# A change to a kernel

A Trainium2 kernel in raw Bass. Each change is traced through the code before it is run; then its result is given, and at the end why.

## The inputs

From the reference program:

~~~python
D_MODEL = 1024
BATCH = 1
SEQ = 1024
DEPTH = 1
DEC_BATCH = 1
DEC_SEQ = 32
PAST_LEN = 256
CHUNK = 64
HEAD_DIM = 64
A_HEADS = D_MODEL // (2 * HEAD_DIM)
A_KV_HEADS = max(1, A_HEADS // 4)
WINDOW = 128
A_PREV_CHUNKS = -(-WINDOW // CHUNK)
A_ROWS = A_PREV_CHUNKS * CHUNK
B_HEADS = D_MODEL // (2 * HEAD_DIM)
B_PREV_CHUNKS = 8
B_ROWS = B_PREV_CHUNKS * CHUNK
REL_CLIP = 128
ROT_DIM = HEAD_DIM // 4
ROPE_THETA = 500000.0
N_GROUPS = 4
EXPERTS_PER_GROUP = 8
TOP_K = 2
EXPERT_FF = D_MODEL // 4
RMS_EPS = 1e-6
MASK_VALUE = -1e30
A_Q = A_HEADS * HEAD_DIM
A_KV = A_KV_HEADS * HEAD_DIM
B_W = B_HEADS * HEAD_DIM
IN_SPLITS = (A_Q, A_Q + A_KV, A_Q + 2 * A_KV, A_Q + 2 * A_KV + B_W, A_Q + 2 * A_KV + 2 * B_W)
IN_WIDTH = A_Q + 2 * A_KV + 3 * B_W
MIX_WIDTH = A_Q + B_W
kernel_name = 'hymba_swa_sink_chunkband_hmoe_step'
~~~

The reference program's inputs, by name, type and shape:

~~~text
x_prompt: float32 [1, 1024, 1024]
x_sample: float32 [1, 32, 1024]
cache_a_k: float32 [1, 1, 128, 2, 64]
cache_a_v: float32 [1, 1, 128, 2, 64]
cache_b_k: float32 [1, 1, 256, 8, 64]
cache_b_v: float32 [1, 1, 256, 8, 64]
norm1: float32 [1, 1024]
w_in: float32 [1, 1024, 2304]
q_norm_a: float32 [1, 64]
k_norm_a: float32 [1, 64]
q_norm_b: float32 [1, 64]
k_norm_b: float32 [1, 64]
sinks_a: float32 [1, 8]
rel_bias_b: float32 [1, 8, 257]
out_norm_a: float32 [1, 512]
out_norm_b: float32 [1, 512]
w_out: float32 [1, 1024, 1024]
norm2: float32 [1, 1024]
w_router_group: float32 [1, 1024, 4]
b_router_group: float32 [1, 4]
w_router_expert: float32 [1, 4, 1024, 8]
b_router_expert: float32 [1, 4, 8]
w_gate: float32 [1, 4, 8, 1024, 256]
w_up: float32 [1, 4, 8, 1024, 256]
w_down: float32 [1, 4, 8, 256, 1024]
~~~

## The kernel

This version passes the check below. Parts that the changes do not touch are left out, as marked.

~~~python
import numpy as np
import concourse.bass as bass
from concourse import mybir
from contextlib import ExitStack
F32 = mybir.dt.float32
BF16 = mybir.dt.bfloat16
I32 = mybir.dt.int32
ALU = mybir.AluOpType
ACT = mybir.ActivationFunctionType
AXX = mybir.AxisListType.X
D = 1024
P = 128
KD = D // P
SEQ, DEC = 1024, 32
NT = SEQ // P + 1
ROWS = NT * P
HD = 64
HEADS = 8
CACHE_A, CACHE_B = 128, 256
EPS = 1e-6
NG, NE, FF = 4, 32, 256
NR = NG + NE
NBLOCK = 48
NINFO = NBLOCK + 3
KW = 5 * P
EW = 2 * KD * FF + 2 * D
W_PART = ((0, KD * FF), (KD * FF, 2 * KD * FF), (2 * KD * FF, EW))
FAR = 1 << 20
BIG = 1e30
CHUNK = (512, 256, 512, 512, 512)
Z_BANK = (0, 1, 2, 3, 1)
CHUNK_AT = (0, 4096, 6144, 10240, 14336)
class Chain:
    def __init__(self, eng, sem):
        self.eng, self.sem, self.base, self.k, self.i, self.per = eng, sem, 0, 0, None, 0
    def enter(self, i, per):
        self.i, self.per, self.k, self.base = i, per, 0, self.base + self.k
    def leave(self, times):
        assert self.k == self.per, (self.k, self.per)
        self.base, self.k, self.i = self.base + times * self.per, 0, None
    def link(self, ins):
        ins.then_inc(self.sem, 1)
        self.k += 1
        v = self.base + self.k
        v = v if self.i is None else self.i * self.per + v
        self.eng.wait_ge(self.sem, v)
def tile_keys(t):
    if t == NT - 1:
        return ([(ROWS, CACHE_A), (SEQ, DEC)], [(ROWS, CACHE_B), (SEQ, DEC)])
    a, b = max(0, t - 1), max(0, t - 4)
    return ([(a * P, (t + 1 - a) * P)], [(b * P, (t + 1 - b) * P)])
def build(nc, d, o):
    ctx = ExitStack()
    with ctx:
        def sem(name):
            return ctx.enter_context(nc.semaphore(name))
        arena = ctx.enter_context(nc.sbuf_tensor("arena", [P, 52700], F32))
        ps = ctx.enter_context(nc.psum_tensor("ps", [P, 8 * 512], F32))
        top = [0]
        def place(n, at=None):
            a = top[0] if at is None else at
            if at is None:
                top[0] += n
            assert a + n <= 52700, (a, n)
            return arena[:, a:a + n]
# ... lines 66 to 69 left out
        sinks = place(HEADS)
# ... lines 71 to 75 left out
        negm = place(2 * 16).rearrange("p (b c) -> p b c", b=2)
        mx = place(2)
        psum_e = place(2 * 16).rearrange("p (b c) -> p b c", b=2)
        esink = place(HEADS)
        rden = place(16)
# ... lines 81 to 87 left out
        qt = place(NT * D).rearrange("p (t g c) -> p t g c", t=NT, g=8)
        row = qt.rearrange("p t g c -> p t (g c)")
# ... lines 90 to 92 left out
        KC = ROWS + CACHE_B
        ktb = place(4 * KC).rearrange("p (g c) -> p g c", g=4)
        KCA = ROWS + CACHE_A
        kta = place(KCA)
# ... lines 97 to 129 left out
        def rt(n):
            return place(NT * n).rearrange("p (t c) -> p t c", t=NT)
        gmx, gsum, gp, idx, v1, v2, e12 = (rt(1) for _ in range(7))
        w12 = rt(2)
# ... lines 134 to 153 left out
        dtop = [free_from]
        def dplace(n):
            dtop[0] += n
            return place(n, dtop[0] - n)
        wx = [dplace(EW) for _ in range(4)][::-1]
        assert rtop <= free_from + 2 * EW
        xg = dplace(4 * D).rearrange("p (b c) -> p b c", b=4)
        xgt = dplace(2 * D).rearrange("p (b k c) -> p b k c", b=2, k=KD)
        yb = dplace(4 * D).rearrange("p (b c) -> p b c", b=4)
        sil = dplace(FF).rearrange("p (b c) -> p b c", b=2)
        hd = dplace(FF).rearrange("p (b c) -> p b c", b=2)
        hdt = dplace(FF).rearrange("p (b c) -> p b c", b=2)
        def bank(n, a=0, b=512):
            return ps[:, n * 512 + a:n * 512 + b]
        o_ps = bank(5)
        SCORES_AT = (0, 512)
        h2d = nc.dram_tensor("h2_rows", [ROWS, D], F32).ap()
        s_const = sem("constants_loaded")
        s_win = [sem(f"w_in{c}_loaded") for c in range(5)]
        s_xt = [sem(f"xt{j}_loaded") for j in range(2)]
        s_xr = [sem(f"xrow{j}_loaded") for j in range(2)]
        s_cache = sem("caches_loaded")
        s_mask = sem("masks_loaded")
        s_bload = sem("bias_loaded")
        s_cload = sem("stage_c_weights_loaded")
        s_xc = [sem(f"residual{j}_loaded") for j in range(2)]
        s_rload = sem("routing_constants_loaded")
        s_xg = sem("xt_scaled")
        s_eps = sem("eps_ready")
        s_ss26 = sem("head_squares_summed")
        s_rs26 = sem("head_rstd_ready")
        s_ssx = sem("x_squares_summed")
        s_rsx = sem("x_rstd_ready")
        s_z = sem("z_chunks_made")
        s_zev = sem("z_chunks_copied")
        s_zn = sem("z_normed")
        s_tr = sem("z_transposed")
        s_tea = sem("transposes_copied_by_act")
        s_tev = sem("transposes_copied_by_dve")
        s_qk = sem("scores_made")
        s_sp = sem("scores_biased")
        s_p = sem("probs_ready")
        s_pt = sem("probs_transposed")
        s_ptv = sem("probs_t_copied_by_dve")
        s_pta = sem("probs_t_copied_by_act")
        s_pv = sem("heads_summed")
        s_es = sem("sinks_exp")
        s_nsk = sem("sinks_shifted")
        s_on = sem("mixer_out_divided")
        s_so = sem("mixer_squares_summed")
        s_og = sem("mixer_out_normed")
        s_t1 = sem("mixer_out_transposed")
        s_ota = sem("ot_copied_by_act")
        s_otv = sem("ot_copied_by_dve")
        s_op = sem("out_projected")
# ... lines 209 to 231 left out
        s_x2o = sem("residual_stored")
        s_w = [[sem(f"expert{j}_{part}_loaded") for part in ("half0", "half1", "down")] for j in range(4)]
        s_g = [sem(f"rows_gathered{j}") for j in range(4)]
        s_gi = sem("indices_copied")
# ... lines 236 to 238 left out
        s_xv = sem("rows_t_copied_by_dve")
        s_gu = sem("gate_up_made")
        s_sil = sem("silu_ready")
        s_h = sem("hidden_ready")
        s_ht = sem("hidden_transposed")
        s_hta = sem("hidden_t_copied")
        s_y = sem("expert_out_made")
        s_ya = sem("expert_out_copied_by_act")
        s_yv = sem("expert_out_copied_by_dve")
        s_add = sem("expert_out_added")
        s_kv = sem("states_stored")
        s_dve = sem("dve_own")
        s_act = sem("act_own")
        s_pool = sem("pool_own")
        C_TR, C_H = 5, 3
        units = [(t, m, h) for t in range(NT) for h in range(HEADS) for m in (0, 1)]
        NU = len(units)
        def unit_info(u):
            t, m, h = units[u]
            segs = tile_keys(t)[m]
            tiles, c = [], 0
            for col, n in segs:
                for k in range(0, n, P):
                    tiles.append((c + k, (col + k) // P, min(P, n - k)))
                c += n
            return t, m, h, segs, tiles, c
        def stat_at(m, h):
            return h // 4 * 8 + m * 4 + h % 4
        def first_bias(t, m):
            if t == NT - 1:
                return 0 if m == 0 else 2 * P
            return ((1 - min(t, 1)) if m == 0 else (4 - min(t, 4))) * P
        def pieces(do, u):
            for t in (u // 16 - 2, u // 16 - 1):
                if 0 <= t < NT:
                    do(t, u - 16 * (t + 1))
        block = ctx.enter_context(nc.Block())
        @block.sync
        def _(sp_):
            def load_x(t, j):
                sp_.dma_start(xt[:, j], d["xT"][t]).then_inc(s_xt[j], 16)
                sp_.dma_start(xr[:, j], d["x"][t]).then_inc(s_xr[j], 16)
            load_x(0, 0)
# ... lines 282 to 299 left out
            sp_.wait_ge(s_zev, 5 + 5 * NT)
            sp_.dma_start(o["kb_p"], ktb[:, :, SEQ - 512:SEQ]).then_inc(s_kv, 16)
            sp_.dma_start(o["ka_p"], kta[:, SEQ - P:SEQ]).then_inc(s_kv, 16)
            sp_.dma_start(o["vb_p"], vb[:, 4:8, :]).then_inc(s_kv, 16)
            sp_.dma_start(o["va_p"], va[:, 7, :]).then_inc(s_kv, 16)
            sp_.dma_start(o["kb_s"], ktb[:, :, SEQ:SEQ + DEC]).then_inc(s_kv, 16)
            sp_.dma_start(o["ka_s"], kta[:, SEQ:SEQ + DEC]).then_inc(s_kv, 16)
            sp_.dma_start(o["vb_s"], vb[0:DEC, 8, :]).then_inc(s_kv, 16)
            sp_.dma_start(o["va_s"], va[0:DEC, 8, :]).then_inc(s_kv, 16)
            def store_rows(t):
                sp_.wait_ge(s_x2, 2 * (t + 1))
                sp_.dma_start(o["y"][t * P:(t + 1) * P, :], row[:, t]).then_inc(s_x2o, 16)
                sp_.wait_ge(s_h2, t + 1)
                sp_.dma_start(h2d[t * P:(t + 1) * P, :], h2[:, t % 2]).then_inc(s_h2o[t % 2], 16)
            for t in range(NT):
# ... lines 315 to 317 left out
                if t >= 1:
                    store_rows(t - 1)
            sp_.wait_ge(s_pv, NU)
            sp_.wait_ge(s_kv, 16 * 8)
            for dst, name in ((c_tri32, "tri32"), (c_steps, "steps"), (c_block, "block"), (c_iota, "iota")):
                sp_.dma_start(dst, d[name].partition_broadcast(P)).then_inc(s_rload, 16)
            for dst, name in ((c_valid, "valid"), (c_far, "far"), (c_token, "token"), (tri, "tri"), (ones, "ones")):
                sp_.dma_start(dst, d[name]).then_inc(s_rload, 16)
            sp_.dma_start(c_row, d["row"].partition_broadcast(P)).then_inc(s_rload, 16)
            sp_.dma_start(c_part, d["part"]).then_inc(s_rload, 16)
            store_rows(NT - 1)
            sp_.wait_ge(s_ctl, 1)
            nb = sp_.value_load(ctl[0:1, NINFO:NINFO + 1], min_val=17, max_val=NBLOCK)
            with sp_.Fori(0, NBLOCK // 4) as i:
                for j in range(4):
                    with sp_.If(i * 4 + j < nb):
# ... lines 334 to 338 left out
                        for part, (c0, c1) in enumerate(W_PART):
                            sp_.dma_start(wx[j][:, c0:c1], d["wexp"][bass.ds(e, 1), :, c0:c1].rearrange("a p c -> p (a c)")
                                          ).then_inc(s_w[j][part], 16)
        @block.gpsimd
        def _(pool):
# ... lines 344 to 346 left out
            def scale_x(wait, j):
                pool.wait_ge(s_xt[j], wait)
                nc.gpsimd.tensor_tensor(xt[:, j], xt[:, j], gain, ALU.mult).then_inc(s_xg, 1)
            scale_x(16, 0)
            with pool.Fori(0, 4) as i:
                scale_x(i * 16 + 16, 1)
                scale_x(i * 16 + 32, 0)
            pool.wait_ge(s_pv, NU)
            pool.wait_ge(s_rv, NT)
            pool.wait_ge(s_h2o[0], 16 * 5)
# ... lines 357 to 366 left out
            def gather(b, j):
                chain.link(nc.gpsimd.tensor_copy(gidx[:, j:j + 1], slot_token[:, bass.ds(b, 1)]))
                pool.sem_inc(s_gi, 1)
                pool.indirect_dma_start(
                    out=xg[:, j], out_offset=None, in_=h2d,
                    in_offset=bass.IndirectOffsetOnAxis(ap=gidx[:, j:j + 1], axis=0),
                    bounds_check=row_bound, oob_is_err=False).then_inc(s_g[j], 16)
            for b in range(3):
                gather(b, b)
            with pool.Fori(0, NBLOCK // 4) as i:
                chain.enter(i, 8)
                for j in range(4):
                    b = i * 4 + j
                    with pool.If(b < nb):
# ... lines 381 to 387 left out
                        pool.indirect_dma_start(
                            out=o["y"], out_offset=bass.IndirectOffsetOnAxis(ap=sidx[:, j % 2:j % 2 + 1], axis=0),
                            in_=yb[:, j], in_offset=None, bounds_check=row_bound,
                            oob_is_err=False, compute_op=ALU.add).then_inc(s_add, 16)
            added = pool.value_load(ctl[0:1, NINFO + 1:NINFO + 2], min_val=16, max_val=16 * (NBLOCK + 4))
            pool.wait_ge(s_add, added)
            pool.wait_ge(s_kv, 16 * 8)
        @block.scalar
        def _(act):
            for c in range(5):
                act.dma_start(w_in[:, CHUNK_AT[c]:CHUNK_AT[c] + KD * CHUNK[c]],
                              d["w_in"][:, CHUNK_AT[c]:CHUNK_AT[c] + KD * CHUNK[c]]).then_inc(s_win[c], 16)
                if c == 0:
# ... lines 401 to 403 left out
                    act.dma_start(rope, d["rope"]).then_inc(s_const, 16)
                    act.dma_start(sinks, d["sinks"].partition_broadcast(P)).then_inc(s_const, 16)
                    act.dma_start(rbias, d["rbias"].partition_broadcast(P)).then_inc(s_const, 16)
            act.dma_start(maska, d["maska"]).then_inc(s_mask, 16)
            act.dma_start(maskb, d["maskb"]).then_inc(s_mask, 16)
            act.dma_start(ktb[:, :, ROWS:], d["ckb"]).then_inc(s_cache, 16)
            act.dma_start(kta[:, ROWS:], d["cka"]).then_inc(s_cache, 16)
            act.dma_start(vb[:, NT:, :], d["cvb"]).then_inc(s_cache, 16)
            act.dma_start(va[:, NT, :], d["cva"]).then_inc(s_cache, 16)
# ... lines 413 to 415 left out
            def rstd(out, ms):
                chain.link(nc.scalar.activation(out, ms, ACT.Ln, bias=eps))
                return nc.scalar.activation(out, out, ACT.Exp, scale=-0.5)
# ... lines 419 to 421 left out
            def square_x(wait, sq1, j):
                act.wait_ge(s_xr[j], wait)
                nc.scalar.activation(xr[:, j], xr[:, j], ACT.Square, scale=D ** -0.5,
                                     accum_out=ssx[:, j:j + 1]).then_inc(s_ssx, 5)
                act.wait_ge(s_ssx, sq1)
                rstd(rsx[:, j:j + 1], ssx[:, j:j + 1]).then_inc(s_rsx, 1)
# ... lines 428 to 440 left out
            def heads_rstd(t1):
                act.wait_ge(s_ss26, t1)
                rstd(rs26, ss26).then_inc(s_rs26, 1)
            def transposes_out(t4, tt, col):
                act.wait_ge(s_tr, t4 + C_TR + 1)
                q = qt[:, tt, 0:4, :] if isinstance(tt, int) else qt[:, bass.ds(tt, 1), 0:4, :].rearrange("p a g c -> p (a g) c")
                nc.scalar.activation(q, bank(5).rearrange("p (g c) -> p g c", g=4), ACT.Copy,
                                     scale=HD ** -0.5).then_inc(s_tea, 1)
                act.wait_ge(s_tr, t4 + C_TR + 2)
                nc.scalar.activation(ktb[:, :, bass.ds(col, P)], bank(6).rearrange("p (g c) -> p g c", g=4),
                                     ACT.Copy).then_inc(s_tea, 1)
# ... lines 452 to 463 left out
            def copy_pt(u):
                _, _, _, _, tiles, _ = unit_info(u)
                cut = (len(tiles) + 1) // 2
                act.wait_ge(s_pt, u + 1)
                rest = tiles[cut:]
                if not rest:
                    act.sem_inc(s_pta, 1)
                    return
                if u >= 2:
                    act.wait_ge(s_pv, u - 1)
                c0 = cut * P
                full = [x for x in rest if x[2] == P]
                ins = None
                if full:
                    c1 = c0 + len(full) * P
                    ins = nc.scalar.activation(pt[:, u % 2, c0:c1], bank(4, 0, c1 - c0), ACT.Copy)
                    c0 = c1
                if len(full) < len(rest):
                    n = rest[-1][2]
                    ins = nc.scalar.activation(pt[0:n, u % 2, c0:c0 + P], bank(4, len(full) * P, len(full) * P + P)[0:n],
                                               ACT.Copy)
                ins.then_inc(s_pta, 1)
            def squares_out(t):
                act.wait_ge(s_on, 2 * (t + 1))
                if t >= 1:
                    act.wait_ge(s_og, 2 * t)
                for m in range(2):
                    ins = nc.scalar.activation(junk[:, 512 * m:512 * m + 512], row[:, t, 512 * m:512 * m + 512], ACT.Square,
                                               scale=512 ** -0.5, accum_out=sso[:, m:m + 1])
                chain.link(ins)
                rstd(rso, sso).then_inc(s_so, 1)
            def act_pieces(t, g):
                if g == 6:
                    act.wait_ge(s_t1, 2 * t + 1)
                    nc.scalar.activation(ot[:, 0:4], bank(6).rearrange("p (g c) -> p g c", g=4), ACT.Copy).then_inc(s_ota, 1)
                if g == 15:
                    act.wait_ge(s_x2, 2 * (t + 1))
                    chain.link(nc.scalar.activation(junk, row[:, t], ACT.Square, scale=D ** -0.5, accum_out=ss2))
                    rstd(rs2, ss2).then_inc(s_s2, 1)
                if g == 18:
                    act.wait_ge(s_t2, 2 * t + 1)
                    nc.scalar.activation(h2t[:, 0:4], bank(6).rearrange("p (g c) -> p g c", g=4), ACT.Copy).then_inc(s_h2a, 1)
            for u in range(NU):
                t, m, h, segs, tiles, width = unit_info(u)
                k = u % 16
                if u >= 3:
                    copy_pt(u - 3)
                act.wait_ge(s_sp, u + 1)
                c = stat_at(m, h)
                nc.scalar.activation(sp[:, u % 4, 0:width], sp[:, u % 4, 0:width], ACT.Exp,
                                     bias=negm[:, t % 2, c:c + 1], accum_out=psum_e[:, t % 2, c:c + 1]).then_inc(s_p, 1)
                if k % 8 == 7:
                    half = k // 8
                    act.wait_ge(s_nsk, 2 * t + half + 1)
                    part = esink[:, 4 * half:4 * half + 4]
                    nc.scalar.activation(part, part, ACT.Exp).then_inc(s_es, 1)
                if k == 3 and t >= 1:
                    squares_out(t - 1)
                pieces(act_pieces, u)
            for u in range(NU - 3, NU):
                copy_pt(u)
            squares_out(NT - 1)
            for u in range(NU, NU + 22):
                pieces(act_pieces, u)
            for n, (t0, t1) in enumerate(((0, NT - 1), (NT - 1, NT))):
                act.wait_ge(s_gx, n + 1)
                nc.scalar.activation(gex[:, t0:t1], gex[:, t0:t1], ACT.Exp).then_inc(s_gxe, 1)
                act.wait_ge(s_v12, n + 1)
                nc.scalar.activation(e12[:, t0:t1], e12[:, t0:t1], ACT.Exp).then_inc(s_v12e, 1)
            act.sem_inc(s_ya, 1)
# ... lines 534 to 536 left out
            def rows_t_out(b3, jj):
                act.wait_ge(s_bx, b3)
                nc.scalar.activation(xgt[:, jj, 0:4], bank(2).rearrange("p (g c) -> p g c", g=4), ACT.Copy).then_inc(s_xa, 1)
            def hidden_t_out(made, f):
                act.wait_ge(s_ht, made)
                nc.scalar.activation(hdt[:, f], bank((4, 7)[f], 0, P), ACT.Copy).then_inc(s_hta, 1)
# ... lines 543 to 558 left out
        def _(dve):
# ... lines 560 to 563 left out
            def norm_z(t5, tt, t1, j):
# ... lines 565 to 569 left out
                link(nc.vector.tensor_reduce(ss26, sqh, AXX, ALU.add))
                nc.vector.tensor_scalar(ss26, ss26, 1.0 / HD, None, ALU.mult).then_inc(s_ss26, 1)
                dve.wait_ge(s_rs26, t1)
                link(nc.vector.tensor_tensor(sqh, zh, rs26.unsqueeze(2).broadcast_to([P, 26, HD]), ALU.mult))
# ... lines 574 to 577 left out
                rp = rope[:, tt, :] if isinstance(tt, int) else rope[:, bass.ds(tt, 1), :].rearrange("p a c -> p (a c)")
                cos = rp[:, 0:8].unsqueeze(1).broadcast_to([P, 10, 8])
                sin = rp[:, 8:16].unsqueeze(1).broadcast_to([P, 10, 8])
                x1, x2 = zh[:, 0:10, 0:8], zh[:, 0:10, 8:16]
                tmp = sqh[:, 0:10]
                nc.vector.tensor_tensor(tmp[:, :, 0:8], x1, cos, ALU.mult)
                nc.vector.tensor_tensor(tmp[:, :, 8:16], x2, sin, ALU.mult)
                nc.vector.tensor_tensor(tmp[:, :, 16:24], x2, cos, ALU.mult)
                link(nc.vector.tensor_tensor(tmp[:, :, 24:32], x1, sin, ALU.mult))
                nc.vector.tensor_tensor(x1, tmp[:, :, 0:8], tmp[:, :, 8:16], ALU.subtract)
                nc.vector.tensor_tensor(x2, tmp[:, :, 16:24], tmp[:, :, 24:32], ALU.add).then_inc(s_zn, 1)
            def transposes_out(t4, tt, col):
                dve.wait_ge(s_tr, t4 + C_TR + 3)
                q = qt[:, tt, 4:8, :] if isinstance(tt, int) else qt[:, bass.ds(tt, 1), 4:8, :].rearrange("p a g c -> p (a g) c")
                nc.vector.tensor_scalar(q, bank(7).rearrange("p (g c) -> p g c", g=4), HD ** -0.5, None,
                                        ALU.mult).then_inc(s_tev, 1)
                dve.wait_ge(s_tr, t4 + C_TR + 4)
                nc.vector.tensor_copy(kta[:, bass.ds(col, P)], bank(4, 0, P)).then_inc(s_tev, 1)
            norm_z(0, 0, 1, 0)
            with dve.Fori(0, 4) as i:
# ... lines 598 to 605 left out
            def copy_pt(u):
                _, _, _, _, tiles, _ = unit_info(u)
                cut = (len(tiles) + 1) // 2
                dve.wait_ge(s_pt, u + 1)
                if u >= 2:
                    dve.wait_ge(s_pv, u - 1)
                full = [x for x in tiles[:cut] if x[2] == P]
                assert len(full) == cut
                nc.vector.tensor_copy(pt[:, u % 2, 0:cut * P], bank(3, 0, cut * P)).then_inc(s_ptv, 1)
            def reciprocals(t, half):
                dve.wait_ge(s_p, 16 * t + 8 * (half + 1))
                dve.wait_ge(s_es, 2 * t + half + 1)
                s8 = psum_e[:, t % 2, 8 * half:8 * half + 8]
                r8 = rden[:, 8 * half:8 * half + 8]
                nc.vector.tensor_copy(r8[:, 4:8], s8[:, 4:8])
                link(nc.vector.tensor_tensor(r8[:, 0:4], s8[:, 0:4], esink[:, 4 * half:4 * half + 4], ALU.add))
                link(nc.vector.reciprocal(r8, r8))
            def divide(t, half):
                dve.wait_ge(s_pv, 16 * t + 8 * (half + 1))
                for m in range(2):
                    a, c = 512 * m + 256 * half, 8 * half + 4 * m
                    ins = nc.vector.tensor_tensor(row[:, t, a:a + 256].rearrange("p (h c) -> p h c", c=HD),
                                                  o_ps[:, 256 * m:256 * m + 256].rearrange("p (h c) -> p h c", c=HD),
                                                  rden[:, c:c + 4].unsqueeze(2).broadcast_to([P, 4, HD]), ALU.mult)
                ins.then_inc(s_on, 1)
            def norm_out(t):
                dve.wait_ge(s_so, t + 1)
                if t == 0:
                    dve.wait_ge(s_cload, 16 * 4)
                for m in range(2):
                    part = row[:, t, 512 * m:512 * m + 512]
                    nc.vector.scalar_tensor_tensor(part, part, rso[:, m:m + 1], g_o[:, 512 * m:512 * m + 512],
                                                   ALU.mult, ALU.mult).then_inc(s_og, 1)
            def dve_pieces(t, g):
                if g == 6:
                    dve.wait_ge(s_t1, 2 * t + 2)
                    nc.vector.tensor_copy(ot[:, 4:8], bank(7).rearrange("p (g c) -> p g c", g=4)).then_inc(s_otv, 1)
                if g in (11, 15):
                    n = (g - 11) // 4
                    dve.wait_ge(s_op, 2 * t + n + 1)
                    if n == 0:
                        dve.wait_ge(s_xc[t % 2], 16 * (t // 2 + 1))
                    nc.vector.tensor_tensor(row[:, t, 512 * n:512 * n + 512], bank(6 + n),
                                            xc[:, t % 2, 512 * n:512 * n + 512], ALU.add).then_inc(s_x2, 1)
                if g == 16:
                    dve.wait_ge(s_s2, t + 1)
                    if t >= 2:
                        dve.wait_ge(s_h2o[t % 2], 16 * (t // 2))
                        dve.wait_ge(s_t2, 2 * (t - 1))
                    nc.vector.scalar_tensor_tensor(h2[:, t % 2], row[:, t], rs2, g2, ALU.mult, ALU.mult).then_inc(s_h2, 1)
                if g == 18:
                    dve.wait_ge(s_t2, 2 * t + 2)
                    nc.vector.tensor_copy(h2t[:, 4:8], bank(7).rearrange("p (g c) -> p g c", g=4)).then_inc(s_h2v, 1)
                if g == 20:
                    dve.wait_ge(s_r, t + 1)
                    nc.vector.tensor_copy(lt[0:NR], bank(6, 0, P)[0:NR]).then_inc(s_lt, 1)
                if g == 21:
                    dve.wait_ge(s_lg, t + 1)
                    nc.vector.tensor_tensor(logits[:, t], bank(7, 0, NR), rbias, ALU.add).then_inc(s_rv, 1)
            for u in range(NU):
                t, m, h, segs, tiles, width = unit_info(u)
                k = u % 16
                c = stat_at(m, h)
                if t == 0 and m == 1:
                    if h == 0:
                        dve.wait_ge(s_bload, 16)
                    link(nc.vector.tensor_tensor(bm[:, h], bm[:, h], maskb, ALU.add))
                if u >= 3:
                    copy_pt(u - 3)
                dve.wait_ge(s_qk, u + 1)
                if u >= 4:
                    dve.wait_ge(s_pt, u - 3)
                b0 = first_bias(t, m)
                at = SCORES_AT[m]
                add = bm[:, h, b0:b0 + width] if m else maska[:, b0:b0 + width]
                link(nc.vector.tensor_tensor_reduce(
                    out=sp[:, u % 4, 0:width], in0=ps[:, at:at + width], in1=add, scale=1.0,
                    scalar=sinks[:, h:h + 1] if m == 0 else -3e38, op0=ALU.add, op1=ALU.max,
                    accum_out=mx[:, u % 2:u % 2 + 1]))
                nc.vector.tensor_scalar(negm[:, t % 2, c:c + 1], mx[:, u % 2:u % 2 + 1], -1.0, None,
                                        ALU.mult).then_inc(s_sp, 1)
                if k == 11:
                    divide(t, 0)
                if k == 3 and t >= 1:
                    divide(t - 1, 1)
                if k == 4 and t >= 1:
                    norm_out(t - 1)
                if k % 8 == 7:
                    half = k // 8
                    dve.wait_ge(s_sp, u + 1)
                    nc.vector.tensor_tensor(esink[:, 4 * half:4 * half + 4], sinks[:, 4 * half:4 * half + 4],
                                            negm[:, t % 2, 8 * half:8 * half + 4], ALU.add).then_inc(s_nsk, 1)
                if k == 9:
                    reciprocals(t, 0)
                if k == 1 and t >= 1:
                    reciprocals(t - 1, 1)
                pieces(dve_pieces, u)
            for u in range(NU - 3, NU):
                copy_pt(u)
            reciprocals(NT - 1, 1)
            divide(NT - 1, 1)
            norm_out(NT - 1)
            for u in range(NU, NU + 8):
                pieces(dve_pieces, u)
            dve.wait_ge(s_rload, 16 * 11)
            tt_, ts_, red = nc.vector.tensor_tensor, nc.vector.tensor_scalar, nc.vector.tensor_reduce
            def wide(x, n):
                return x.broadcast_to([P, x.shape[1], n])
            def top_one(values, best, scratch, at, hot, iota, n):
                link(red(best, values, AXX, ALU.max))
                link(tt_(scratch, values, wide(best, n), ALU.is_lt))
                link(ts_(scratch, scratch, 1000.0, None, ALU.mult))
                link(tt_(scratch, scratch, iota, ALU.add))
                link(red(at, scratch, AXX, ALU.min))
                link(tt_(hot, iota, wide(at, n), ALU.is_equal))
            def choose(t0, t1):
                dve.wait_ge(s_rv, t1)
# ... lines 723 to 725 left out
                gl, el = logit[:, :, 0:NG], logit[:, :, NG:NR]
                iota4 = c_iota[:, 0:NG].unsqueeze(1).broadcast_to([P, n, NG])
                iota32 = c_iota.unsqueeze(1).broadcast_to([P, n, NE])
                top_one(gl, gmx_, geq_, idx_, goh_, iota4, NG)
                tt_(gex_, gl, wide(gmx_, NG), ALU.subtract).then_inc(s_gx, 1)
                link(ts_(geq_, goh_, BIG, -BIG, ALU.mult, ALU.add))
                e4 = el.rearrange("p t (g e) -> p t g e", g=NG)
                m4 = m32_.rearrange("p t (g e) -> p t g e", g=NG)
                for g in range(NG):
                    ins = tt_(m4[:, :, g], e4[:, :, g], wide(goh_[:, :, g:g + 1], 8), ALU.mult)
                link(ins)
                for g in range(NG):
                    ins = tt_(m4[:, :, g], m4[:, :, g], wide(geq_[:, :, g:g + 1], 8), ALU.add)
                link(ins)
                top_one(m32_, v1_, eq_, idx_, oh1_, iota32, NE)
# ... lines 741 to 744 left out
                link(tt_(eq_, oh1_, oh2_, ALU.add))
                tt_(mb[:, t0:t1], eq_, wide(c_valid[:, t0:t1].unsqueeze(2), NE), ALU.mult).then_inc(s_mb, 1)
            choose(0, NT - 1)
            for u in range(NU + 8, NU + 22):
# ... lines 749 to 758 left out
            link(ts_(cmpb, incl, c_part, None, ALU.is_le))
            red(bexp, cmpb, AXX, ALU.add).then_inc(s_bx1, 1)
            dve.wait_ge(s_bx2, 1)
            link(ts_(ctlf[0:1, 0:NINFO], ps[0:1, 512:512 + NINFO], NE - 1.0, None, ALU.min))
# ... lines 763 to 785 left out
            for n0, n1 in ((0, NT - 1), (NT - 1, 2 * NT)):
                n = n1 - n0
                def pairs(x, c):
                    return x.rearrange("p t k -> p (t k)")[:, n0:n1].unsqueeze(2).broadcast_to([P, n, c])
# ... lines 790 to 792 left out
                tt_(in_block[:, n0:n1, 0], hot, pairs(c_token, NINFO), ALU.mult)
                tt_(in_block[:, n0:n1, 1], hot, pairs(w12, NINFO), ALU.mult).then_inc(s_in, 1)
            dve.wait_ge(s_tab, 1)
            ts_(slot_token, bank(1, 0, NINFO), float(FAR), None, ALU.add)
# ... lines 797 to 801 left out
            def rows_t_out(b3, jj):
                dve.wait_ge(s_bx, b3)
                nc.vector.tensor_copy(xgt[:, jj, 4:8], bank(3).rearrange("p (g c) -> p g c", g=4)).then_inc(s_xv, 1)
            rows_t_out(3, 0)
            with dve.Fori(0, NBLOCK // 4) as i:
                for j in range(4):
                    b = i * 4 + j
                    with dve.If(b < nb):
                        gate = slot_weight[:, bass.ds(b, 1)]
                        for f in range(2):
                            dve.wait_ge(s_sil, i * 8 + (2 * j + f + 1))
                            nc.vector.scalar_tensor_tensor(hd[:, f], bank(f, P, 2 * P), gate,
                                                           sil[:, f], ALU.mult, ALU.mult).then_inc(s_h, 1)
                        rows_t_out(i * 4 + (j + 4), (j + 1) % 2)
                        dve.wait_ge(s_y, i * 8 + (2 * j + 10))
# ... lines 817 to 819 left out
        def _(pe):
            mm = nc.tensor.matmul
            pe.sem_inc(s_z, 1)
            pe.sem_inc(s_tr, C_TR)
            pe.sem_inc(s_y, 8)
            pe.sem_inc(s_bx, 2)
            def project(t5, t1, j, first=False):
                pe.wait_ge(s_xg, t1)
                for c in range(5):
                    if first:
                        pe.wait_ge(s_win[c], 16)
                    pe.wait_ge(s_zev, t5 + {1: 5, 4: 7}.get(c, c + 1))
                    for k in range(KD):
                        a = CHUNK_AT[c] + k * CHUNK[c]
                        ins = mm(bank(Z_BANK[c], 0, CHUNK[c]), xt[:, j, k, :], w_in[:, a:a + CHUNK[c]],
                                 start=(k == 0), stop=(k == KD - 1))
                    ins.then_inc(s_z, 1)
            def transposes(t2, t1, j):
                pe.wait_ge(s_zn, t1)
                for c0, n, bk, at, freed, v in ((0, 4, 5, 0, s_tea, 1), (1152, 4, 6, 0, s_tea, 2),
                                                (640, 4, 7, 0, s_tev, 1), (512, 1, 4, 0, s_tev, 2)):
                    pe.wait_ge(freed, t2 + v)
                    for g in range(n):
                        ins = nc.tensor.transpose(bank(bk, at + g * P, at + g * P + P), z[:, j, c0 + g * P:c0 + g * P + P], ident)
                    ins.then_inc(s_tr, 1)
            project(0, 1, 0, first=True)
            pe.wait_ge(s_const, 16 * 6)
            with pe.Fori(0, 4) as i:
                for j in range(2):
                    project(i * 10 + 5 * (j + 1), i * 2 + (j + 2), 1 - j)
                    transposes(i * 4 + 2 * j, i * 2 + (j + 1), j)
            transposes(2 * (NT - 1), NT, 0)
            def scores(u):
                if u >= NU:
                    return
                t, m, h, segs, tiles, width = unit_info(u)
                if u >= 2:
                    pe.wait_ge(s_sp, u - 1)
                half, g = (h // 4, h % 4) if m == 0 else (h % 2, 4 + h // 2)
                a = half * HD
                q = qt[a:a + HD, t, g, :]
                kt = kta[a:a + HD] if m == 0 else ktb[a:a + HD, g - 4]
                out0 = SCORES_AT[m]
                c, runs = 0, []
                for col, n in segs:
                    k = 0
                    while k < n:
                        at = out0 + c + k
                        step = min(n - k, 512 - at % 512)
                        runs.append((at, step, col + k))
                        k += step
                    c += n
                for at, step, col in runs:
                    ins = mm(ps[:, at:at + step], q, kt[:, col:col + step], start=True, stop=True)
                ins.then_inc(s_qk, 1)
            def transpose_probs(u):
                t, m, h, segs, tiles, width = unit_info(u)
                pe.wait_ge(s_p, u + 1)
                if u >= 1:
                    pe.wait_ge(s_ptv, u)
                    pe.wait_ge(s_pta, u)
                cut = (len(tiles) + 1) // 2
                for i, (c, _, n) in enumerate(tiles):
                    dst = bank(3, i * P, i * P + P) if i < cut else bank(4, (i - cut) * P, (i - cut) * P + P)
                    ins = nc.tensor.transpose(dst[0:n], sp[:, u % 4, c:c + n], ident)
                ins.then_inc(s_pt, 1)
            def values(u):
                t, m, h, segs, tiles, width = unit_info(u)
                pe.wait_ge(s_ptv, u + 1)
                pe.wait_ge(s_pta, u + 1)
                if u % 8 == 0 and u >= 8:
                    pe.wait_ge(s_on, u // 8)
                at = 256 * m + h % 4 * HD
                for i, (c, vt, n) in enumerate(tiles):
                    v = va[0:n, vt, (h // 4) * HD:(h // 4 + 1) * HD] if m == 0 else vb[0:n, vt, h * HD:(h + 1) * HD]
                    ins = mm(o_ps[:, at:at + HD], pt[0:n, u % 2, i * P:i * P + P], v,
                             start=(i == 0), stop=(i == len(tiles) - 1))
                ins.then_inc(s_pv, 1)
            def pe_pieces(t, g):
                if g == 5:
                    pe.wait_ge(s_og, 2 * (t + 1))
                    if t >= 1:
                        pe.wait_ge(s_lt, t)
                    for c in range(KD):
                        if c == 4 and t >= 1:
                            pe.wait_ge(s_rv, t)
                        ins = nc.tensor.transpose(bank(6 + c // 4, c % 4 * P, c % 4 * P + P), row[:, t, c * P:c * P + P], ident)
                        if c % 4 == 3:
                            ins.then_inc(s_t1, 1)
                if 7 <= g < 15:
# ... lines 910 to 914 left out
                    for c in range(2 * quarter, 2 * quarter + 2):
                        ins = mm(bank(6 + n), ot[:, c], w_out[:, c, 512 * n:512 * n + 512], start=(c == 0), stop=(c == KD - 1))
                    if quarter == 3:
                        ins.then_inc(s_op, 1)
# ... lines 919 to 921 left out
                        ins = nc.tensor.transpose(bank(6 + c // 4, c % 4 * P, c % 4 * P + P), h2[:, t % 2, c * P:c * P + P], ident)
                        if c % 4 == 3:
                            ins.then_inc(s_t2, 1)
                if g == 19:
                    pe.wait_ge(s_h2a, t + 1)
                    pe.wait_ge(s_h2v, t + 1)
                    for c in range(KD):
                        ins = mm(bank(6, 0, P)[0:NR], wr[:, c], h2t[:, c], start=(c == 0), stop=(c == KD - 1))
                    ins.then_inc(s_r, 1)
                if g == 20:
                    pe.wait_ge(s_lt, t + 1)
                    nc.tensor.transpose(bank(7, 0, NR), lt[0:NR], ident[0:NR, 0:NR]).then_inc(s_lg, 1)
            pe.wait_ge(s_cache, 16 * 4)
            scores(0)
            for u in range(NU):
                scores(u + 1)
                if u >= 2:
                    transpose_probs(u - 2)
                if u >= 3:
                    values(u - 3)
                pieces(pe_pieces, u)
            for u in range(NU, NU + 3):
                if u < NU + 2:
                    transpose_probs(u - 2)
                values(u - 3)
            for u in range(NU, NU + 22):
                pieces(pe_pieces, u)
            pe.wait_ge(s_mb, 2)
            pe.wait_ge(s_rv, NT)
            for t in range(NT):
                for s in range(t + 1):
                    mm(ps[:, t * NE:t * NE + NE], tri if s == t else ones, mb[:, s], start=(s == 0), stop=(s == t))
            for s in range(NT):
                ins = mm(ps[:, NT * NE:NT * NE + NE], ones, mb[:, s], start=(s == 0), stop=(s == NT - 1))
            ins.then_inc(s_cum, 1)
            pe.wait_ge(s_bx1, 1)
            mm(ps[0:1, 512:512 + P], bexp, ident, start=True, stop=True).then_inc(s_bx2, 1)
            for n in range(2 * NT):
                if n in (0, NT - 1):
                    pe.wait_ge(s_in, 1 if n == 0 else 2)
                ins = mm(bank(1, 0, 2 * NINFO), in_row[:, n], in_block[:, n].rearrange("p a c -> p (a c)"),
                         start=(n == 0), stop=(n == 2 * NT - 1))
            ins.then_inc(s_tab, 1)
            pe.wait_ge(s_slot, 1)
            nb = pe.value_load(ctl[0:1, NINFO:NINFO + 1], min_val=17, max_val=NBLOCK)
            def rows_t(wait, jj):
                pe.wait_ge(s_g[jj], wait)
                for g in range(8):
                    ins = nc.tensor.transpose(bank(2 + g // 4, g % 4 * P, g % 4 * P + P), xg[:, jj, g * P:g * P + P], ident)
                ins.then_inc(s_bx, 1)
            def hidden_t(made, f):
                pe.wait_ge(s_h, made)
                nc.tensor.transpose(bank((4, 7)[f], 0, P), hd[:, f], ident).then_inc(s_ht, 1)
# ... lines 975 to 1003 left out
INS = ["xT", "x", "w_in", "g1", "ident", "g64", "rope", "sinks", "rbias", "ckb", "cka", "cvb", "cva", "bias", "maskb",
       "maska", "g_o", "w_out", "g2", "wr", "tri32", "steps", "block", "iota", "valid", "far", "token", "row", "part",
       "tri", "ones", "wexp"]
OUTS = {"y": [ROWS, D], "ka_p": [P, P], "va_p": [P, P], "kb_p": [P, 4, 512], "vb_p": [P, 4, 512],
        "ka_s": [P, DEC], "va_s": [DEC, P], "kb_s": [P, 4, DEC], "vb_s": [DEC, 512]}
def kernel(**inputs):
# ... lines 1010 to 1014 left out
    L = {}
# ... lines 1016 to 1072 left out
    for name in INS:
        arr = np.ascontiguousarray(L[name])
        arrays["in_" + name] = arr
        d[name] = nc.dram_tensor("in_" + name, arr.shape, mybir.dt.from_np(arr.dtype), kind="ExternalInput").ap()
    for name, shape in OUTS.items():
        o[name] = nc.dram_tensor("out_" + name, shape, F32, kind="ExternalOutput").ap()
# ... lines 1079 to 1081 left out
    def keys_b(k, n):
        return np.ascontiguousarray(k.transpose(2, 1, 0)).reshape(1, 1, n, 8, HD)
# ... lines 1084 to 1089 left out
~~~

## The check

Each version is built for the chip and then run in the instruction-level simulator with its race detector on. The run must end, and the outputs must be finite and agree with the reference within bounds. A version can fail by a data race, a semaphore race, a deadlock, NaN or inf, wrong values, a read of memory that it has not written, or a refusal by the build. The simulator fills memory that was never written with NaN and refuses most reads of bytes that still belong to an earlier tile. The race detector takes semaphore waits and drains, with what follows from them, as order. Queue order serves between TensorE's matmuls and transposes, except in the row-tile case below; on another engine it does not order a compute instruction's write after an earlier compute instruction's read, whatever the distance. It also counts as data races, when nothing orders them, two engines on one PSUM bank and 32-partition quadrant, reads included; two matmuls from different row tiles of one tiling mode into one bank and quadrant; and two Pool instructions in which different Q7 cores both read or both write the same 16 partitions, the cores being counted from each operand's start partition. A wait on an engine's compute instruction covers its earlier compute instructions. Most reads of SBUF or PSUM bytes last written under another tensor's name are refused, padding included.

## Change 1, to the kernel above

~~~diff
--- before.py
+++ after.py
@@ -166,7 +166,8 @@
         def bank(n, a=0, b=512):
             return ps[:, n * 512 + a:n * 512 + b]
         o_ps = bank(5)
-        SCORES_AT = (0, 512)
+        def scores_at(u, width):
+            return 0 if u % 2 == 0 else 1024 - max(0, width - 512)
         h2d = nc.dram_tensor("h2_rows", [ROWS, D], F32).ap()
         s_const = sem("constants_loaded")
         s_win = [sem(f"w_in{c}_loaded") for c in range(5)]
@@ -190,7 +191,7 @@
         s_tr = sem("z_transposed")
         s_tea = sem("transposes_copied_by_act")
         s_tev = sem("transposes_copied_by_dve")
-        s_qk = sem("scores_made")
+        s_qk = [sem("scores0_made"), sem("scores1_made")]
         s_sp = sem("scores_biased")
         s_p = sem("probs_ready")
         s_pt = sem("probs_transposed")
@@ -251,7 +252,7 @@
         s_act = sem("act_own")
         s_pool = sem("pool_own")
         C_TR, C_H = 5, 3
-        units = [(t, m, h) for t in range(NT) for h in range(HEADS) for m in (0, 1)]
+        units = [(t, m, (j + 4 * s, 2 * j + s)[m]) for t in range(NT) for j in range(4) for m in (0, 1) for s in (0, 1)]
         NU = len(units)
         def unit_info(u):
             t, m, h = units[u]
@@ -263,7 +264,9 @@
                 c += n
             return t, m, h, segs, tiles, c
         def stat_at(m, h):
-            return h // 4 * 8 + m * 4 + h % 4
+            return h // 4 * 8 + 4 + h % 4 if m else h % 4 // 2 * 8 + h // 4 * 2 + h % 2
+        def sink_part(x, half):
+            return x.rearrange("p (s h) -> p s h", s=2)[:, :, 2 * half:2 * half + 2]
         def first_bias(t, m):
             if t == NT - 1:
                 return 0 if m == 0 else 2 * P
@@ -515,7 +518,7 @@
                 if k % 8 == 7:
                     half = k // 8
                     act.wait_ge(s_nsk, 2 * t + half + 1)
-                    part = esink[:, 4 * half:4 * half + 4]
+                    part = sink_part(esink, half)
                     nc.scalar.activation(part, part, ACT.Exp).then_inc(s_es, 1)
                 if k == 3 and t >= 1:
                     squares_out(t - 1)
@@ -618,15 +621,21 @@
                 s8 = psum_e[:, t % 2, 8 * half:8 * half + 8]
                 r8 = rden[:, 8 * half:8 * half + 8]
                 nc.vector.tensor_copy(r8[:, 4:8], s8[:, 4:8])
-                link(nc.vector.tensor_tensor(r8[:, 0:4], s8[:, 0:4], esink[:, 4 * half:4 * half + 4], ALU.add))
+                link(nc.vector.tensor_tensor(r8[:, 0:4].rearrange("p (s h) -> p s h", s=2),
+                                             s8[:, 0:4].rearrange("p (s h) -> p s h", s=2), sink_part(esink, half), ALU.add))
                 link(nc.vector.reciprocal(r8, r8))
             def divide(t, half):
                 dve.wait_ge(s_pv, 16 * t + 8 * (half + 1))
                 for m in range(2):
-                    a, c = 512 * m + 256 * half, 8 * half + 4 * m
-                    ins = nc.vector.tensor_tensor(row[:, t, a:a + 256].rearrange("p (h c) -> p h c", c=HD),
-                                                  o_ps[:, 256 * m:256 * m + 256].rearrange("p (h c) -> p h c", c=HD),
-                                                  rden[:, c:c + 4].unsqueeze(2).broadcast_to([P, 4, HD]), ALU.mult)
+                    c = 8 * half + 4 * m
+                    out = row[:, t, 512 * m:512 * m + 512]
+                    if m == 0:
+                        out = out.rearrange("p (s h c) -> p s h c", s=2, c=HD)[:, :, 2 * half:2 * half + 2]
+                    else:
+                        out = out.rearrange("p (a s h c) -> p a s h c", a=2, s=2, c=HD)[:, half]
+                    ins = nc.vector.tensor_tensor(out, o_ps[:, 256 * m:256 * m + 256].rearrange("p (s h c) -> p s h c", s=2, c=HD),
+                                                  rden[:, c:c + 4].rearrange("p (s h) -> p s h", s=2).unsqueeze(3).broadcast_to([P, 2, 2, HD]),
+                                                  ALU.mult)
                 ins.then_inc(s_on, 1)
             def norm_out(t):
                 dve.wait_ge(s_so, t + 1)
@@ -672,11 +681,11 @@
                     link(nc.vector.tensor_tensor(bm[:, h], bm[:, h], maskb, ALU.add))
                 if u >= 3:
                     copy_pt(u - 3)
-                dve.wait_ge(s_qk, u + 1)
+                dve.wait_ge(s_qk[u % 2], u // 2 + 1)
                 if u >= 4:
                     dve.wait_ge(s_pt, u - 3)
                 b0 = first_bias(t, m)
-                at = SCORES_AT[m]
+                at = scores_at(u, width)
                 add = bm[:, h, b0:b0 + width] if m else maska[:, b0:b0 + width]
                 link(nc.vector.tensor_tensor_reduce(
                     out=sp[:, u % 4, 0:width], in0=ps[:, at:at + width], in1=add, scale=1.0,
@@ -693,8 +702,9 @@
                 if k % 8 == 7:
                     half = k // 8
                     dve.wait_ge(s_sp, u + 1)
-                    nc.vector.tensor_tensor(esink[:, 4 * half:4 * half + 4], sinks[:, 4 * half:4 * half + 4],
-                                            negm[:, t % 2, 8 * half:8 * half + 4], ALU.add).then_inc(s_nsk, 1)
+                    nc.vector.tensor_tensor(sink_part(esink, half), sink_part(sinks, half),
+                                            negm[:, t % 2, 8 * half:8 * half + 4].rearrange("p (s h) -> p s h", s=2),
+                                            ALU.add).then_inc(s_nsk, 1)
                 if k == 9:
                     reciprocals(t, 0)
                 if k == 1 and t >= 1:
@@ -852,26 +862,32 @@
             def scores(u):
                 if u >= NU:
                     return
-                t, m, h, segs, tiles, width = unit_info(u)
                 if u >= 2:
-                    pe.wait_ge(s_sp, u - 1)
-                half, g = (h // 4, h % 4) if m == 0 else (h % 2, 4 + h // 2)
-                a = half * HD
-                q = qt[a:a + HD, t, g, :]
-                kt = kta[a:a + HD] if m == 0 else ktb[a:a + HD, g - 4]
-                out0 = SCORES_AT[m]
-                c, runs = 0, []
-                for col, n in segs:
-                    k = 0
-                    while k < n:
-                        at = out0 + c + k
-                        step = min(n - k, 512 - at % 512)
-                        runs.append((at, step, col + k))
-                        k += step
-                    c += n
-                for at, step, col in runs:
-                    ins = mm(ps[:, at:at + step], q, kt[:, col:col + step], start=True, stop=True)
-                ins.then_inc(s_qk, 1)
+                    pe.wait_ge(s_sp, u)
+                runs = []
+                for v in (u, u + 1):
+                    t, m, h, segs, tiles, width = unit_info(v)
+                    c = scores_at(v, width)
+                    for col, n in segs:
+                        k = 0
+                        while k < n:
+                            step = min(n - k, 512 - c % 512)
+                            runs.append((v, c, step, col + k))
+                            c, k = c + step, k + step
+                first = [r for r in runs if r[0] == u]
+                second = [r for r in runs if r[0] == u + 1]
+                if width > 512:
+                    first, second = first[::-1], second[::-1]
+                for a, b in zip(first, second):
+                    for v, at, step, col in (a, b):
+                        t, m, h = units[v]
+                        g = h % 4 if m == 0 else h // 2
+                        r = v % 2 * HD
+                        q = qt[r:r + HD, t, 4 * m + g, :]
+                        kt = kta[r:r + HD] if m == 0 else ktb[r:r + HD, g]
+                        ins = mm(ps[:, at:at + step], q, kt[:, col:col + step], start=True, stop=True)
+                        if (v, at, step, col) in (first[-1], second[-1]):
+                            ins.then_inc(s_qk[v % 2], 1)
             def transpose_probs(u):
                 t, m, h, segs, tiles, width = unit_info(u)
                 pe.wait_ge(s_p, u + 1)
@@ -889,7 +905,7 @@
                 pe.wait_ge(s_pta, u + 1)
                 if u % 8 == 0 and u >= 8:
                     pe.wait_ge(s_on, u // 8)
-                at = 256 * m + h % 4 * HD
+                at = stat_at(m, h) % 8 * HD
                 for i, (c, vt, n) in enumerate(tiles):
                     v = va[0:n, vt, (h // 4) * HD:(h // 4 + 1) * HD] if m == 0 else vb[0:n, vt, h * HD:(h + 1) * HD]
                     ins = mm(o_ps[:, at:at + HD], pt[0:n, u % 2, i * P:i * P + P], v,
@@ -934,12 +950,13 @@
             pe.wait_ge(s_cache, 16 * 4)
             scores(0)
             for u in range(NU):
-                scores(u + 1)
                 if u >= 2:
                     transpose_probs(u - 2)
                 if u >= 3:
                     values(u - 3)
                 pieces(pe_pieces, u)
+                if u % 2 == 1:
+                    scores(u + 1)
             for u in range(NU, NU + 3):
                 if u < NU + 2:
                     transpose_probs(u - 2)
~~~

### Trace

1. The hunks, in order.
- `SCORES_AT` becomes `scores_at(u, width)`: PSUM columns in banks 0 to 2.
- `s_qk` becomes two semaphores, one per parity of `u`.
- `units` reordered: pairs (s = 0, 1) share `t` and `m`; touches `bm`, `sp`, `negm`, `psum_e` indices.
- `stat_at` remapped for m = 0; `sink_part` is a [P, 2, 2] view of `esink` and `sinks`.
- ScalarE Exp on `sink_part(esink, half)`.
- `reciprocals`: [P, 2, 2] views of `rden`, `psum_e`, `esink`.
- `divide`: 4-D views of `row`, `o_ps` (bank 5), `rden`.
- VectorE waits on `s_qk[u % 2]`, reads `ps` at `scores_at`.
- `esink` add through `sink_part`.
- `scores(u)` makes two units, interleaved, on partitions 0-63 and 64-127; waits `s_sp >= u`.
- `values`: `at` in bank 5 from `stat_at`.
- `scores(u + 1)` moves to the end of odd trips.

2. Unit order. Tile 0: u0 (0,0,0), u1 (0,0,4), u2 (0,1,0), u3 (0,1,1), u4 (0,0,1), u5 (0,0,5), u6 (0,1,2), u7 (0,1,3). The second eight hold A heads 2, 6, 3, 7 and B heads 4 to 7. `stat_at(0, h)` for h = 0, 1, 4, 5 gives 0, 1, 2, 3; for 2, 3, 6, 7 it gives 8 to 11. `sink_part(x, 0)` selects heads 0, 1, 4, 5, the same order as `negm[..., 0:4]`. For m = 1 slots 4-7 and 12-15 stay. Each half writes its eight statistics within its own eight units.

3. Does the query half match? `r = v % 2 * HD` equals `s * 64`. For m = 0, h = j + 4s, so h // 4 = s and g = j, as the old `(h // 4, h % 4)`. For m = 1, h % 2 = s and `4 * m + g` = 4 + h // 2. The operands are unchanged.

4. Score placement. Widths from `tile_keys`: m = 0 gives 128, 256, and 160 at t = 8; m = 1 gives 128, 256, 384, 512, 640 (t = 4 to 7), and 288 at t = 8. Up to 512 the even unit is at 0 (bank 0) and the odd unit at 1024 (bank 2). At 640 the even unit covers 0-640: bank 0 whole, bank 1 columns 0-128. The odd unit starts at 1024 − 128 = 896: step min(640, 512 − 384) = 128 in bank 1 columns 384-512, then 512 in bank 2. Columns are disjoint and no matmul crosses a bank, yet both units share bank 1 over all 128 partitions.

5. Do two row tiles meet in one bank at width 640? First at u = 66, (4,1,0) and (4,1,1). Reversed lists: `first` = [bank 1, bank 0], `second` = [bank 2, bank 1]. Issue order:
- M1: rows 0-63, bank 1, no increment.
- M2: rows 64-127, bank 2, no increment.
- M3: rows 0-63, bank 0, increments `s_qk[0]`.
- M4: rows 64-127, bank 1, increments `s_qk[1]`.
M1 and M4 have K = 64 operands starting at partitions 0 and 64, hence different row tiles of one tiling mode. Both write bank 1 on all four quadrants. The loop `for a, b in zip(first, second)` holds no `wait_ge` and no drain. The Trainium skill, "PSUM — Partial Sum Buffer", states that different row tiles may not access one bank at the same time, that software must synchronise them, and that such writes raised the collision error. The check grants queue order between TensorE's matmuls and transposes except between two matmuls from different row tiles of one tiling mode into one bank and quadrant. The reversal only spaces M1 and M4 by two instructions; nothing orders them.

6. Is there a second conflict in bank 1? VectorE for u = 66 runs `dve.wait_ge(s_qk[0], 34)`, met by M3, then `tensor_tensor_reduce` reads `ps[:, 0:640]`, which includes bank 1. M4 is issued after M3 and writes bank 1 columns 384-512. The wait on `s_qk[0]` covers M3 and earlier instructions, not M4. The same page says that a different address in the same bank and quadrant still collides, and that guarding goes by bank and quadrant. VectorE's read and M4's write are two engines on bank 1 with no order between them. This is a data race, repeated for every m = 1 pair of tiles 4 to 7.

7. Do earlier pairs conflict? At u = 0 the two units use banks 0 and 2, rows 0-63 and 64-127 apart. `scores(u)` waits `s_sp >= u`, the `tensor_scalar` of unit u − 1, which follows the linked reduces of units u − 2 and u − 1; those waited on both `s_qk`. So each pair is ordered after the previous pair's matmuls and reads. Bank 2 before u = 1 held `Z_BANK` chunk 2; its release lies in `chunks_out`, which is left out.

8. Semaphore counts. `s_qk[0]` reaches u // 2 + 1 at even u: 1 at u = 0, 34 at u = 66, 72 at u = 142. At t = 8 each unit has two runs (ROWS part, SEQ part), and only the last tuple increments. The last call `scores(144)` returns at `u >= NU`. Counts agree with the waits.

9. Deadlock? PE at the end of trip u (odd) waits `s_sp >= u + 1`, VectorE's trip u. That trip needs `copy_pt(u - 3)`, so `s_pt >= u - 2`, given by `transpose_probs(u - 3)` in PE trip u − 1, and `s_qk` from `scores(u - 1)`, already issued. `divide(t, 0)` at k = 11 needs `s_pv >= 16t + 8`, from `values(16t + 7)` in PE trip 16t + 10, whose predecessors wait only on VectorE trip 16t + 9. It comes after the `s_sp` increment of its trip. `values(16t + 8)` runs in trip k = 11 and finds it. Part of `pe_pieces` is left out; the printed waits form no cycle.

10. Output layout. `at = stat_at % 8 * HD` puts A heads 0, 1, 4, 5 at 0 to 192 and B heads at 256 to 448. In `divide`, m = 0 writes `row` heads (s, 2·half + h), which are 0, 1, 4, 5 for half 0; m = 1 writes heads 4·half to 4·half + 3. Each view has three free dimensions and one PSUM input. Does `divide(t, 0)` overwrite queries still needed? `row` aliases `qt`: half 0, m = 0 writes columns 0-128 and 256-384, groups g = 0 and g = 2. Group 2 is the query of A heads 2 and 6, units k = 8, 9, read before VectorE's waits at those trips; k = 11 is later. For m = 1 it writes groups 4 and 5, read at k = 2, 3, 6, 7. Groups 3 and 7, read at k = 12 to 15, are untouched. No clobbering.

11. `esink` reuse: half 0 is written at k = 7, read at k = 9; half 1 at k = 15 and k = 1 of the next tile, on disjoint heads, with `s_nsk` and `s_es` as before. `bm[:, h]` gets its mask once per head at t = 0.

12. Weighing. Values, counts and waits hold through tile 3. At u = 66 two bank 1 conflicts arise on every schedule, since no semaphore edge exists: M1 against M4 across row tiles first, then VectorE's read against M4. The forecast is a data race.

Verdict before the run: it fails with a data race (chance of passing: 7 in 100).

### Result

The version failed with a data race.

~~~text
PsumBankConflict: PSUM bank conflict (core 0): PE WRITE(ps) and the earlier PE WRITE(ps) both use PSUM bank 1, partitions 0-31, and nothing orders them: the earlier instruction is PE instruction #926 and engine PE is only synchronized with PE instructions through #907. PSUM collision: two Tensor Engine matmuls from different row tiles (stationary operands at SBUF partitions 0 and 64, tiling mode 64x128) write the same PSUM bank quadrant (partitions 0-127 and 0-127) without ordering. The PE array runs different row tiles of one tiling mode concurrently; on trn2 this is NRT error 1004 (PSUM_COLLISION) at 4 or more fp32 columns per matmul and silently wrong sums at 1-2 columns.
Prior Instruction I-5087 :  PE Matmult wait:S[scores_biased]>=66 out=[dt.float32@ps_set+512:[[4096, 128], [1, 128]]] in=[dt.float32@arena_set+11853:[[52700, 64], [1, 128]], dt.float32@arena_set+5837:[[52700, 64], [1, 128]]] start_tensor_calc=True stop_tensor_calc=True tile_size=(64, 128) tile_position=(0, 0) 
Current Instruction I-5090 :  PE Matmult out=[dt.float32@ps_set+896:[[4096, 128], [1, 128]]] in=[dt.float32@arena_set+3384141:[[52700, 64], [1, 128]], dt.float32@arena_set+3378637:[[52700, 64], [1, 128]]] start_tensor_calc=True stop_tensor_calc=True tile_size=(64, 128) tile_position=(64, 0)  update:S[scores1_made]++1
~~~

## Trying a fix

Step 5 found it: #926 (I-5090, partition 64, column 896) is M4, I-5087 (partition 0, column 512) is M1, with PE synchronized only through #907. The repair must order M4 after M1 and, for step 6, VectorE's even-unit read after M4.

~~~diff
--- before.py
+++ after.py
@@ -683,4 +683,6 @@
                     copy_pt(u - 3)
                 dve.wait_ge(s_qk[u % 2], u // 2 + 1)
+                if width > 512 and u % 2 == 0:
+                    dve.wait_ge(s_qk[1], u // 2 + 1)
                 if u >= 4:
                     dve.wait_ge(s_pt, u - 3)
@@ -881,4 +883,6 @@
                 for a, b in zip(first, second):
                     for v, at, step, col in (a, b):
+                        if width > 512 and (v, at, step, col) == second[-1]:
+                            pe.wait_ge(s_qk[0], u // 2 + 1)
                         t, m, h = units[v]
                         g = h % 4 if m == 0 else h // 2
~~~

M3 raises `s_qk[0]` to `u // 2 + 1` before M4, so PE's wait is met and covers M1. VectorE's second wait places its bank 1 read after M4. Both counts exist already, and later increments follow `s_sp`, so neither a semaphore race nor a deadlock arises. M1 to M3 still alternate row tiles. The remaining risk is a hidden fault in the reordered heads or the left-out lines, which seems small. Chance of passing: 88 in 100.

The patched version passed the check.

The simulator passed the patched version, which was not run on a chip. PE's wait orders M1 before M4, so the fault is cured, with more order than needed: "covers M1" also takes in M3, so the overlap of M3 and M4 is given up in wide pairs. The message gives #926 to "the earlier instruction", I-5087, not to I-5090. VectorE's added wait was not tested alone.

## Why change 1 failed

The Trainium skill, "PSUM — Partial Sum Buffer", leaves the ordering of different row tiles on one bank to software. In the original kernel `SCORES_AT = (0, 512)` kept neighbouring units in different banks, and `pe.wait_ge(s_sp, u - 1)` ordered each reuse. The hazard is a hardware one (error 1004 on overlap), but whether these two matmuls overlap on a chip, with two 512-column matmuls issued between them, was not run.

The trace in hindsight. Steps 4 and 5 decided it. Step 9 is false in "whose predecessors wait only on VectorE trip 16t + 9": in PE trip 16t + 10, `transpose_probs(16t + 8)` waits `s_ptv >= 16t + 8`, which `copy_pt(16t + 7)` gives in VectorE trip 16t + 10. That precedes k = 11, so the conclusion stands. Step 7 left bank 2's release to the unprinted `chunks_out`, and step 9 rested partly on left-out lines of `pe_pieces`; the patched version's pass shows no fault at either. Step 6's conflict was not reported; the patched version closes it.

To carry over. When matmul streams from different row tiles of one tiling mode are interleaved, work out the PSUM banks and quadrants of each at every width. Two matmuls from different row tiles of that mode that share a bank and quadrant need an order beyond queue order, such as a semaphore wait, and another engine that reads there must be ordered against the writes of both streams.
